# Hybrid block: gated spatial mixing, chunked linear recurrence, output projection, cross-attention

A Trainium2 kernel in Tile, and a series of changes to it. Each change is traced through the code, then its result is given.

The kernel projects 1024 tokens, runs a spatial gating part, then a chunked recurrence with decay in pool `rw`, and ends with the output projection and, in pool `tail`, cross-attention. The recurrence covers eight halves (four head pairs, two halves of 512 tokens each), and each half has eight chunks of 64. For each half the generators `elementwise`, `grams`, `turn` and `solve` prepare operands, `serial` carries the state through the chunks in 24 steps, and `outputs` and `finish` add the part inside a chunk, normalise and store to `y_scr`. `drive` interleaves these generators with steps of the `dense` generator, window by window, on a model clock `t`; TensorE keeps this code order under `tc.manual_schedule`. Tile derives the semaphores from the order in which the code reads and writes each tile, so a reader emitted before its writer is not made to wait for it.

## The inputs

The reference program's inputs, by name, type and shape:

~~~text
x: float32 [1, 1024, 1024]
mem: float32 [1, 256, 1024]
ln_mix_g: float32 [1, 1024]
w_in: float32 [1, 1024, 3712]
sgu_ln_g: float32 [1, 512]
sgu_ln_b: float32 [1, 512]
sgu_ws: float32 [1, 4, 128, 128]
sgu_bs: float32 [1, 4, 128]
sgu_out_g: float32 [1, 512]
rw_mu: float32 [1, 2176]
rw_w0: float32 [1, 512]
rw_w2: float32 [1, 64, 512]
rw_a0: float32 [1, 512]
rw_a2: float32 [1, 64, 512]
rw_k_k: float32 [1, 512]
rw_k_a: float32 [1, 512]
rw_r_k: float32 [1, 8, 64]
rw_gn_g: float32 [1, 512]
rw_gn_b: float32 [1, 512]
w_out: float32 [1, 1024, 1024]
ln_x_g: float32 [1, 1024]
ln_mem_g: float32 [1, 1024]
w_q: float32 [1, 1024, 1024]
w_kv: float32 [1, 1024, 2048]
w_o: float32 [1, 1024, 1024]
ln_f_g: float32 [1024]
~~~

## The kernel

This version passes the check below. Parts that the changes do not touch are left out, as marked.

~~~python
from contextlib import ExitStack, nullcontext
import math
from itertools import chain
import concourse.bass as bass
import concourse.tile as tile
from concourse import mybir
from concourse._compat import with_exitstack
F32 = mybir.dt.float32
F32R = mybir.dt.float32r
AF = mybir.ActivationFunctionType
ALU = mybir.AluOpType
AX = mybir.AxisListType
PSUM = bass.MemoryType.PSUM
DRAM = bass.MemoryType.DRAM
P = 128
T = 1024
KT = 8
HT = 512
C = 64
NC = HT // C
NPAIR = 4
LOGA = math.exp(-0.5)
SHIFT = 19.4
W_RAW = 3
QC = 4
NRA = 3
W_Y1 = (0.0, 0.02)
W_G = (0.0, 0.13)
W_T0 = (0.28, 0.40)
W_Y0 = (0.56, 0.58)
W_T1 = (0.60, 0.70)
W_S = (0.72, 1.0)
W_E = (0.30, 0.98)
W_F = (0.08, 0.36)
D_BIG = 0.685
D_STEP = 0.235
D_HOP = (1.2, 0.95, 1.3)
D_G = (1.55, 0, 1.55, 0, 0)
D_T = (0.23, 0.46)
D_E = (1.0, 0, 0.8, 0.46, 0, 0, 0.87)
D_Y = (0.85,)
D_S = (1.3, 1.3, 2.2, 1.3)
D_F = (0, 0, 0.46)
N_PROJ = (14, 28, 36)
W_HL = 3
N_KV = (11, 14)
N_AHEAD = 3
N_X = 3
P_RAW = 4
P_HL = 2
LAG = 2
W_KF = (0, 0.858)
W_VF = (0.5, 1.1)
W_TH = (0.454, 0.7)
W_TP = (0.874, 0.894)
W_X0 = (0.072, 1.092)
W_X1 = (0.0, 1.0)
CST = {}
# ... lines 59 to 64 left out
CST_W = _o
CST_1 = CST["id16"][0]
VEC = {}
# ... lines 68 to 72 left out
VEC_W = _o
@with_exitstack
def tile_hybrid_block(ctx: ExitStack, tc: tile.TileContext, x, xT, mem, memT, cst_d, vec_d, w_sv, w_blk, w2_d, a2_d,
                      wsT_d, bs_d, w_out_d, w_qT_d, w_kv_d, w_o_d, lnf_d, out):
    nc = tc.nc
    const = ctx.enter_context(tc.tile_pool(name="const", bufs=1))
    big = ctx.enter_context(tc.tile_pool(name="big", bufs=1))
    wp = ctx.enter_context(tc.tile_pool(name="wp", bufs=1))
    psA = ctx.enter_context(tc.tile_pool(name="psA", bufs=3, space=PSUM))
    psB = ctx.enter_context(tc.tile_pool(name="psB", bufs=1, space=PSUM))
    psC = ctx.enter_context(tc.tile_pool(name="psC", bufs=1, space=PSUM))
    dram = ctx.enter_context(tc.tile_pool(name="dram", bufs=1, space=DRAM))
    def mm_ps():
        return psA.tile([P, 512], F32, name="mm")
    def co_ps():
        return psB.tile([P, 512], F32, name="co", bufs=2)
    def cb_ps():
        return psB.tile([P, 512], F32, name="cb")
    def ce_ps():
        return psB.tile([P, 512], F32, name="co", bufs=2)
    cst = const.tile([P, CST_1], F32, name="cst")
    vec = const.tile([P, VEC_W], F32, name="vec")
    nc.sync.dma_start(out=vec, in_=vec_d)
    def cs_(n):
        o, w = CST[n]
        return cst[:, o:o + w]
    def vc(n, i):
        o, _ = VEC[n]
        return vec[:, o + i:o + i + 1]
    def vcs(n):
        o, w = VEC[n]
        return vec[:, o:o + w]
    ident = cs_("ident")
    ones = cs_("ones")
    mhalf = const.tile([P, 16], F32, name="mhalf")
    nc.gpsimd.memset(mhalf, -0.5)
    shiftp = const.tile([P, 2], F32, name="shiftp")
    nc.gpsimd.memset(shiftp[:, 0:1], SHIFT)
    nc.gpsimd.memset(shiftp[:, 1:2], -SHIFT)
    warm = const.tile([P, 1], F32, name="warm")
    nc.scalar.activation(out=warm, in_=shiftp[:, 0:1], func=AF.Square)
    der = const.tile([P, 17 + 7 * 4], F32, name="der")
# ... lines 115 to 120 left out
    s_r = const.tile([P, 8], F32, name="s_r")
    mr = const.tile([P, 2], F32, name="mr")
    mbc = const.tile([P, 256], F32, name="mbc")
    y_scr = dram.tile([KT, P, T], F32, name="y_scr")
    kv_scr = dram.tile([16, P, 256], F32, name="kv_scr")
    def rsqrt_small(dst, src, scale, eps, pool):
        n = src.shape[-1] if len(src.shape) == 2 else None
        t = pool.tile([P, 16], F32, name="rs_t")[:, 0:n]
        nc.vector.tensor_scalar(out=t, in0=src, scalar1=scale, scalar2=eps, op0=ALU.mult, op1=ALU.add)
        nc.gpsimd.tensor_tensor(out=dst, in0=t, in1=mhalf[:, 0:n], op=ALU.pow)
    def split(hi, lo, src, eng=None):
        nc.scalar.copy(out=hi, in_=src)
        (eng or nc.vector).tensor_tensor(out=lo, in0=src, in1=hi.bitcast(F32), op=ALU.subtract)
    def fetch(src, shape):
        raw = wp.tile(shape, F32, name="w_raw", bufs=W_RAW)
        nc.sync.dma_start(out=raw, in_=src)
        return raw
    def halves(raw, shape, eng=None):
        hi = wp.tile(shape, F32R, name="w_hi", bufs=W_HL)
        lo = wp.tile(shape, F32R, name="w_lo", bufs=W_HL)
        split(hi, lo, raw, eng)
        return hi, lo
    def load_split(src, shape, eng=None):
        return halves(fetch(src, shape), shape, eng)
    def load_blk(src, eng=None):
        return [load_split(src[:, 4 * g:4 * g + 4, :], [P, 4, P], eng) for g in range(2)]
    def mm3(ps, lh, ll, rh, rl, first, last):
        nc.tensor.matmul(ps, lh, rh, start=first, stop=False)
        nc.tensor.matmul(ps, lh, rl, start=False, stop=False)
        nc.tensor.matmul(ps, ll, rh, start=False, stop=last)
    def col_sum(st, i, src):
        for j in range(2):
            nc.tensor.matmul(st[64 * j:64 * j + 64, 2 * i:2 * i + 2], src[:, 64 * j:64 * j + 64], ones[:, 0:2],
                             start=True, stop=True)
    def col_rstd(r, st, n, scale, eps, pool):
        rsqrt_small(r, st[:, 0:2 * n:2], scale, eps, pool)
    def bcast_cols(r, n, ps, pool):
        bc = pool.tile([P, 4, P], F32, name="st_bc")
        nc.scalar.copy(out=bc[:, 0:n, :], in_=r.unsqueeze(2).broadcast_to([P, n, P]))
        for i in range(n):
            nc.tensor.transpose(out=ps[:, i * P:(i + 1) * P], in_=bc[:, i, :], identity=ident)
    xh = [big.tile([P, T], F32R, name=f"xh{k}", tag=f"big0{k}") for k in range(KT)]
    xl = [big.tile([P, T], F32R, name=f"xl{k}", tag=f"big1{k}") for k in range(KT)]
    def weave(streams):
        order = sorted((lo + (hi - lo) * (i + 0.5) / max(n, 1), j)
                       for j, (g, n, lo, hi) in enumerate(streams) for i in range(n))
        for _, j in order:
            next(streams[j][0], None)
    def drain(g):
        for _ in g:
            pass
    sgv = ctx.enter_context(ExitStack())
    sv_p = sgv.enter_context(tc.tile_pool(name="sgv", bufs=1))
    vh = sv_p.tile([P, KT, 512], F32R, name="vh")
    vl = sv_p.tile([P, KT, 512], F32R, name="vl")
    vn = sv_p.tile([P, 8, 512], F32, name="vn")
    def v_tile(i):
# ... lines 178 to 183 left out
        vg = sv_p.tile([P, 512], F32, name="vg", bufs=2)
        nc.scalar.activation(out=vg, in_=ps, func=AF.Gelu)
        st = sv_p.tile([P, 6], F32, name="bst", bufs=2)
        mv = sv_p.tile([P, 2], F32, name="bmv", bufs=2)
        nc.vector.bn_stats(out=st, in_=vg)
        nc.vector.bn_aggr(out=mv, in_=st)
        rs = sv_p.tile([P, 1], F32, name="brs", bufs=2)
# ... lines 191 to 194 left out
    with tc.tile_pool(name="pre", bufs=1) as pre:
        mh = pre.tile([P, KT, 256], F32R, name="mh")
        ml = pre.tile([P, KT, 256], F32R, name="ml")
        def p_fetch(b, g):
            if g == 0:
                return fetch(w_kv_d[b][:, 0:4, :], [P, 4, P])
            raw = pre.tile([P, 4, P], F32, name="p_raw", bufs=P_RAW)
            nc.sync.dma_start(out=raw, in_=w_kv_d[b][:, 4:8, :])
            return raw
        def p_halves(raw, g):
            if g == 0:
                return halves(raw, [P, 4, P])
            hi = pre.tile([P, 4, P], F32R, name="p_hi", bufs=P_HL)
            lo = pre.tile([P, 4, P], F32R, name="p_lo", bufs=P_HL)
            split(hi, lo, raw)
            return hi, lo
        xr = [[None] * 4, [None] * 4]
        def x_load(h, k2):
            xr[h][k2] = t = pre.tile([P, 2, HT], F32, name=f"xr{h}{k2}", tag=f"xr{k2}")
            nc.sync.dma_start(out=t, in_=xT[:, 2 * k2:2 * k2 + 2, h * HT:(h + 1) * HT])
        mraw = [pre.tile([P, 4, 256], F32, name=f"mraw{g}", tag=f"xr{2 + g}") for g in range(2)]
        raws = []
        for g in range(2):
            for i in range(2):
                nc.sync.dma_start(out=mraw[g][:, 2 * i:2 * i + 2, :], in_=memT[:, 4 * g + 2 * i:4 * g + 2 * i + 2, :])
                if i == 0:
                    raw = wp.tile([P, 4, P], F32, name="w_raw", bufs=W_RAW)
# ... lines 222 to 256 left out
        def kv_evac(b):
            ps = pend[b]
            pend[b] = kv = pre.tile([P, 256], F32, name="kv", bufs=3)
            nc.scalar.copy(out=kv, in_=ps[:, 0:256])
        def kv_store(b):
            nc.sync.dma_start(out=kv_scr[b], in_=pend.pop(b))
        def x_half(h):
            ts = slice(h * HT, (h + 1) * HT)
            acc = []
            for k2 in range(4):
                sq = pre.tile([P, 2, HT], F32, name="sq", bufs=3)
# ... lines 268 to 280 left out
            xs = pre.tile([P, 4], F32, name="xs")
# ... lines 282 to 294 left out
        def v_weights():
            for k in range(KT):
                split(vh[:, k, :], vl[:, k, :], fetch(w_sv[:, k, :], [P, 512]))
                yield
# ... lines 299 to 325 left out
    def z_block(b, evac):
        for _ in z_gen(b, evac):
            pass
    with tc.tile_pool(name="sgu", bufs=1) as sg_p:
        mst = sg_p.tile([P, 2], F32, name="mst")
        for i in range(2):
            mt = sg_p.tile([P, T], F32, name="ut", bufs=2)
# ... lines 333 to 342 left out
        wsm = sg_p.tile([P, 4, P], F32, name="wsm")
        nc.sync.dma_start(out=wsm, in_=wsT_d)
        nc.vector.tensor_tensor(out=wsm, in0=wsm, in1=cs_("causal").unsqueeze(1).broadcast_to([P, 4, P]), op=ALU.mult)
        bsb = sg_p.tile([P, 4, P], F32, name="bsb")
# ... lines 347 to 352 left out
        acc = sg_p.tile([P, T], F32, name="acc")
        for j in range(4):
            ut = sg_p.tile([P, T], F32, name="ut", bufs=2)
            q = sg_p.tile([P, T], F32, name="q", bufs=2)
            sg = sg_p.tile([P, T], F32, name="sg", bufs=2)
            def u_evac(h, ps, ut=ut):
                nc.scalar.activation(out=ut[:, h * HT:(h + 1) * HT], in_=ps, func=AF.Gelu)
            def g_evac(h, ps, sg=sg):
                th = sg_p.tile([P, HT], F32, name="gth", bufs=2)
                nc.scalar.activation(out=th, in_=ps, func=AF.Tanh, scale=0.5)
                nc.vector.scalar_tensor_tensor(out=sg[:, h * HT:(h + 1) * HT], in0=th, scalar=1.0, in1=ps,
                                               op0=ALU.add, op1=ALU.mult)
            z_block(j, u_evac)
            z_block(4 + j, g_evac)
            for h in range(2):
# ... lines 368 to 380 left out
                else:
                    sq = sg_p.tile([P, HT], F32, name="ssq", bufs=2)
# ... lines 383 to 392 left out
    with tc.tile_pool(name="rw", bufs=1) as rw:
        cst2 = rw.tile([P, CST_W - CST_1], F32, name="cst2")
# ... lines 395 to 397 left out
        st_d = [rw.tile([P, P], F32, name=f"stdiag{i}") for i in range(2)]
        ab_d = [rw.tile([P, P], F32, name=f"abdiag{i}") for i in range(2)]
        z_buf = [rw.tile([P, NC, C], F32, name=f"zz{i}") for i in range(2)]
        for t in st_d + ab_d + z_buf:
            nc.gpsimd.memset(t, 0.0)
        nt_scr = [dram.tile([2, 2, QC, C + 1, C], F32, name=f"nt_scr{i}") for i in range(2)]
        t_img = [dram.tile([2, 2, QC, C + 1, C], F32, name=f"t_img{i}") for i in range(2)]
        zero = rw.tile([P, 520], F32, name="zero", tag="E")
# ... lines 406 to 408 left out
        def diag(d):
            return bass.AP(tensor=d.tensor, offset=d.offset, ap=[[16 * C + 16, 64], [C, 16], [1, 16]])
        whi = [rw.tile([P, 512], F32R, name=f"whi{i}") for i in range(2)]
        wlo = [rw.tile([P, 512], F32R, name=f"wlo{i}") for i in range(2)]
        for i, wd in enumerate((w2_d, a2_d)):
            raw = rw.tile([P, 512], F32, name="lraw", tag="th1")
            nc.sync.dma_start(out=raw[0:64], in_=wd)
            nc.sync.dma_start(out=raw[64:128], in_=wd)
            nc.scalar.copy(out=whi[i], in_=raw)
            rows = slice(64 * i, 64 * i + 64)
            nc.gpsimd.memset(wlo[i][64 - 64 * i:128 - 64 * i].bitcast(F32), 0.0)
            nc.vector.tensor_tensor(out=wlo[i][rows], in0=raw[rows], in1=whi[i][rows].bitcast(F32), op=ALU.subtract)
        carry = {}
        def shift_evac(b, h, ps, dst):
            t1 = rw.tile([P, HT + 1], F32, name="t1")
            if h == 0:
                nc.gpsimd.memset(t1[:, 0:1], 0.0)
            else:
                nc.gpsimd.tensor_copy(out=t1[:, 0:1], in_=carry[b])
            nc.scalar.activation(out=t1[:, 1:HT + 1], in_=ps, func=AF.Copy, scale=vc("mu", b))
            if h == 0:
                carry[b] = rw.tile([P, 1], F32, name="carry", bufs=2)
                nc.gpsimd.tensor_copy(out=carry[b], in_=t1[:, HT:HT + 1])
            nc.vector.scalar_tensor_tensor(out=dst, in0=ps, scalar=d_mu[:, b:b + 1], in1=t1[:, 0:HT],
                                           op0=ALU.mult, op1=ALU.add)
        def gate(dst):
            th = rw.tile([P, HT], F32, name="gth", tag="t1")
            nc.scalar.activation(out=th, in_=dst, func=AF.Tanh, scale=0.5)
            nc.vector.scalar_tensor_tensor(out=dst, in0=th, scalar=1.0, in1=dst, op0=ALU.add, op1=ALU.mult)
        halves_u = [dict(p=i // 2, h=i % 2) for i in range(2 * NPAIR)]
        quarters = [dict(u=halves_u[i // 2]) for i in range(4 * NPAIR)]
        def z_evac(p, w):
            def ev(h, ps):
                u = halves_u[2 * p + h]
                u["rkvg"[w]] = dst = rw.tile([P, HT], F32, name="z" + "rkvg"[w], bufs=(5, 2, 3, 3)[w])
                shift_evac(1 + 4 * p + w, h, ps, dst)
                if w == 3:
                    gate(dst)
            return ev
        def z_stream(blocks, then):
            num = lambda pw: 9 + 4 * pw[0] + pw[1]
            nxt = load_blk(w_blk[num(blocks[0])])
            for n, pw in enumerate(blocks):
                cur, nxt, raws = nxt, [], []
                for h in range(2):
                    ps = mm_ps()
                    ts = slice(h * HT, (h + 1) * HT)
                    for kk in range(KT):
                        hi, lo = cur[kk // 4]
                        mm3(ps, hi[:, kk % 4, :], lo[:, kk % 4, :], xh[kk][:, ts], xl[kk][:, ts], kk == 0, kk == 7)
                        i = 8 * h + kk
                        if n + 1 < len(blocks):
                            if i in (1, 2):
                                raws.append(fetch(w_blk[num(blocks[n + 1])][:, 4 * i - 4:4 * i, :], [P, 4, P]))
                            if i in (8, 12):
                                nxt.append(halves(raws[len(nxt)], [P, 4, P]))
                        elif i == 12:
                            next(then)
                        if kk < 7:
# ... lines 468 to 470 left out
        zwa = rw.tile([P, T], F32, name="zwa", tag="bk")
        z_block(8, lambda h, ps: shift_evac(0, h, ps, zwa[:, h * HT:(h + 1) * HT]))
        lstk = []
        for i in range(2):
            f = rw.tile([64, T], F32, name="lf", tag="ra", bufs=NRA)
            stk = rw.tile([P, T], F32R, name=f"lstk{i}")
            if i == 0:
                nc.scalar.activation(out=f, in_=zwa[0:64], func=AF.Tanh)
            else:
                nc.scalar.copy(out=f, in_=zwa[64:128])
            rh, rl = slice(64 * i, 64 * i + 64), slice(64 - 64 * i, 128 - 64 * i)
            nc.scalar.copy(out=stk[rh], in_=f)
            src = zwa[64:128] if i else f
            nc.vector.tensor_tensor(out=stk[rl], in0=src, in1=stk[rh].bitcast(F32), op=ALU.subtract)
            lstk.append(stk)
        c3 = lambda t: t.rearrange("p (c t) -> p c t", t=C)
        flat = lambda t: t.rearrange("p c t -> p (c t)")
        R = (slice(0, 64), slice(64, 128))
        state = {"i": 0}
        def elementwise(u):
            p, h = u["p"], u["h"]
            r, k = u["r"], u["k"]
            ts = slice(h * HT, (h + 1) * HT)
            pc = slice(p * P, (p + 1) * P)
            if h == 0:
                rkb = rw.tile([P, P], F32, name="rkb")
# ... lines 497 to 500 left out
            for i in range(2):
# ... lines 502 to 504 left out
                t = rw.tile([P, HT], F32, name=f"th{i}")
# ... lines 506 to 509 left out
            nc.vector.tensor_scalar(out=thw, in0=thw, scalar1=0.5, scalar2=0.5, op0=ALU.mult, op1=ALU.add)
            cs = rw.tile([P, HT], F32, name="cs")
            nc.vector.tensor_tensor_scan(out=cs, data0=rmask, data1=thw, initial=0.0, op0=ALU.mult, op1=ALU.add)
            kk = rw.tile([P, HT], F32, name="kk", tag="kk")
            nc.scalar.activation(out=kk, in_=k, func=AF.Copy, scale=vc("k_k", p))
            sq = thw
            nc.scalar.activation(out=sq, in_=kk, func=AF.Square)
            yield
            E = rw.tile([P, NC, C + 1], F32, name="E")
            nc.gpsimd.memset(E[:, :, 0:1], math.exp(SHIFT))
            nc.scalar.activation(out=E[:, :, 1:C + 1], in_=c3(cs), func=AF.Exp, scale=-LOGA, bias=shiftp[:, 0:1])
            dc = rw.tile([P, NC], F32, name="dc", bufs=3)
# ... lines 522 to 529 left out
            dn = rw.tile([P, 8], F32, name="dn")
            nc.vector.tensor_scalar(out=dn, in0=n2[:, 0:8], scalar1=1e-24, scalar2=-2.0, op0=ALU.max, op1=ALU.mult)
            nc.vector.reciprocal(out=dn, in_=dn)
            yield
            ra = rw.tile([P, NC, 2, C], F32, name="ra", bufs=NRA)
            nc.vector.tensor_tensor(out=ra[:, :, 0, :], in0=c3(r), in1=E[:, :, 1:C + 1], op=ALU.mult)
            nc.vector.tensor_tensor(out=ra[:, :, 1, :], in0=c3(kk), in1=E[:, :, 0:C], op=ALU.mult)
            db = sq
            nc.scalar.copy(out=db.rearrange("p (i c) -> p i c", i=8), in_=dn.unsqueeze(2).broadcast_to([P, 8, 64]))
            dps = ce_ps()
            for i in range(4):
# ... lines 541 to 544 left out
            bk = rw.tile([P, NC, 2, C], F32, name="bk")
# ... lines 546 to 558 left out
        def grams(i):
            u = halves_u[i]
            ra, bk = u["ra"], u["bk"]
            m_r = cs_("mask_r").unsqueeze(1).broadcast_to([P, QC, C])
            m_a = cs_("mask_a").unsqueeze(1).broadcast_to([P, QC, C])
            ns, ti = nt_scr[i % 2], t_img[i % 2]
            for j in range(2):
                gr = rw.tile([P, QC, 2, C], F32, name="gr", bufs=4)
                an = rw.tile([P, QC, C], F32, name="an", bufs=2)
                nt1 = rw.tile([P, QC, C], F32, name="nt1", bufs=2)
                ak1 = rw.tile([P, QC, C], F32, name="ak1", bufs=2)
                pss = [co_ps().rearrange("p (c x t) -> p c x t", c=QC, x=2) for _ in range(2)]
                for c in range(QC):
                    cc = QC * j + c
                    for hh, x in ((0, 0), (1, 1), (0, 1), (1, 0)):
                        nc.tensor.matmul(pss[hh][R[x], c, :, :], bk[R[hh], cc, x, :], ra[R[hh], cc, :, :],
                                         start=True, stop=True)
                for hh in (1, 0):
                    ps = pss[hh]
                    if hh == 0:
                        nc.vector.tensor_tensor(out=an, in0=ps[:, :, 1, :], in1=m_a, op=ALU.mult)
                    else:
                        nc.vector.tensor_tensor(out=nt1[64:128], in0=ps[0:64, :, 1, :], in1=m_a[0:64], op=ALU.mult)
                        nc.vector.tensor_tensor(out=ak1[64:128], in0=ps[64:128, :, 1, :], in1=m_a[64:128], op=ALU.mult)
                    nc.sync.dma_start(out=ns[j, hh, :, 0:C, :].rearrange("c s t -> s c t"), in_=(an, nt1)[hh][R[hh]])
                    nc.vector.tensor_tensor(out=gr[:, :, hh, :], in0=ps[:, :, 0, :], in1=m_r, op=ALU.mult)
                    yield
                quarters[2 * i + j].update(gr=gr, ntl=(an, nt1), akl=(an, ak1))
                if j == 0:
                    L, X = [flat(t)[0:64].rearrange("p (s t) -> p s t", s=16) for t in (ak1, nt1)]
            nc.sync.dma_start(out=L, in_=diag(ns))
            nc.vector.tensor_tensor(out=X, in0=L.rearrange("p s t -> p t s"), in1=id16, op=ALU.add)
            for s in range(1, 15):
                m = 15 - s
                tmp = rw.tile([64, 56], F32, name="xtmp", bufs=2)[:, 0:m * s].rearrange("p (a b) -> p a b", a=m)
                nc.vector.tensor_tensor(out=tmp, in0=L[:, s, s + 1:16].unsqueeze(2).broadcast_to([64, m, s]),
                                        in1=X[:, s, 0:s].unsqueeze(1).broadcast_to([64, m, s]), op=ALU.mult)
                nc.vector.tensor_tensor(out=X[:, s + 1:16, 0:s], in0=X[:, s + 1:16, 0:s], in1=tmp, op=ALU.add)
            nc.sync.dma_start(out=diag(ti), in_=X)
            u["t16"] = t16 = rw.tile([P, NC, C], F32, name="t16")
            for j in range(2):
                for hh in range(2):
                    nc.sync.dma_start(out=t16[R[hh], QC * j:QC * j + QC, :],
                                      in_=ti[j, hh, :, 0:C, :].rearrange("c s t -> s c t"))
            yield
        def turn(n):
            q, u = quarters[n], quarters[n]["u"]
            bk, c0 = u["bk"], QC * (n % 2)
            avt = rw.tile([P, QC, P], F32, name="avt", bufs=3)
            bkt = rw.tile([P, QC, P], F32, name="bkt", bufs=3)
            ps = co_ps().rearrange("p (c x) -> p c x", c=4)
            for i in range(2):
                nc.tensor.transpose(out=ps[:, i, :], in_=u["v"][:, C * c0 + i * P:C * c0 + (i + 1) * P], identity=ident)
            for j in range(2):
                nc.scalar.copy(out=avt[64:128, j::2, :], in_=ps[R[j], 0:2, :])
            yield
            ps = co_ps().rearrange("p (c x) -> p c x", c=QC)
            for c in range(QC):
                nc.tensor.transpose(out=ps[:, c, :], in_=bk[:, c0 + c, :, :], identity=ident)
            nc.scalar.copy(out=bkt, in_=ps)
            q.update(avt=avt, bkt=bkt)
            yield
        def solve(i):
            u, qs = halves_u[i], quarters[2 * i:2 * i + 2]
            t16 = u["t16"]
            of = lambda key, hh, c, rows: qs[c // QC][key][hh][rows, c % QC, :]
            def pair_mm(ps, fl, fr):
                ps = ps.rearrange("p (c t) -> p c t", c=NC)
                for c in range(NC):
                    for hh in range(2):
                        nc.tensor.matmul(ps[R[hh], c, :], fl(hh, c), fr(hh, c), start=True, stop=True)
                return ps
            tt = rw.tile([P, NC, C], F32, name="tt", bufs=2)
            z1, z2 = z_buf
            odd = lambda t: t.rearrange("p c (b k) -> p c b k", b=2)[:, :, :, 0:16]
            akv = rw.tile([P, NC, C], F32, name="akv", bufs=2)
            mk = lambda m, w: cs_(m)[:, 0:w].unsqueeze(1).broadcast_to([P, NC, w])
            nc.vector.transpose(out=flat(tt), in_=flat(t16))
            ps = pair_mm(cb_ps(), lambda hh, c: of("ntl", hh, c, R[hh]), lambda hh, c: t16[R[hh], c, :])
            m16 = cs_("m16").rearrange("p (b k) -> p b k", b=2)[:, :, 0:16].unsqueeze(1).broadcast_to([P, NC, 2, 16])
            nc.vector.tensor_tensor(out=odd(z1), in0=odd(ps), in1=m16, op=ALU.mult)
            yield
            ps = pair_mm(cb_ps(), lambda hh, c: tt[R[hh], c, :], lambda hh, c: z1[R[hh], c, :])
            nc.vector.tensor_tensor(out=odd(t16), in0=odd(t16), in1=odd(ps), op=ALU.add)
            nc.vector.transpose(out=flat(tt), in_=flat(t16))
            yield
            ps = pair_mm(cb_ps(), lambda hh, c: of("ntl", hh, c, R[hh]), lambda hh, c: t16[R[hh], c, :])
            pa = pair_mm(co_ps(), lambda hh, c: of("akl", hh, c, R[1]), lambda hh, c: qs[c // QC]["avt"][R[1], c % QC, R[hh]])
            nc.vector.tensor_tensor(out=z2[:, :, 0:32], in0=ps[:, :, 0:32], in1=mk("m32", 32), op=ALU.mult)
            nc.scalar.copy(out=akv, in_=pa)
            yield
            ps = pair_mm(cb_ps(), lambda hh, c: z2[R[hh], c, :], lambda hh, c: tt[R[hh], c, :])
            nc.vector.tensor_tensor(out=tt[:, :, 32:64], in0=tt[:, :, 32:64], in1=ps[:, :, 32:64], op=ALU.add)
            u.update(tt=tt, akv=akv)
            yield
        def serial(i):
            u = halves_u[i]
            ra, dc, tt, akv = u["ra"], u["dc"], u["tt"], u["akv"]
            u["y"] = ytok = rw.tile([P, 4, P], F32, name="ytok", bufs=2)
            for c in range(NC):
                q = quarters[2 * i + c // QC]
                avt, bkt, cq = q["avt"], q["bkt"], c % QC
                first = i % 2 == 0 and c == 0
                last = i % 2 == 1 and c == NC - 1
                n = state["i"]
                state["i"] += 1
                dcc = dc[:, c:c + 1]
                s_old, s_new, ab = st_d[n % 2], st_d[(n + 1) % 2], ab_d[n % 2]
                us = psC.tile([P, 3, P], F32, name="us")
                yc = ytok[R[c % 2], c // 2, :]
                if first:
                    nc.gpsimd.memset(yc, 0.0)
                    for hh in range(2):
                        nc.vector.tensor_copy(out=ab[R[hh], R[hh]], in_=akv[R[hh], c, :])
                else:
                    nc.tensor.matmul(us[:, 0, :], ra[:, c, :, :], s_old, start=True, stop=True)
                    for hh in range(2):
                        nc.vector.tensor_tensor(out=ab[R[hh], R[hh]], in0=us[R[1], 0, R[hh]], in1=akv[R[hh], c, :],
                                                op=ALU.add)
                    if not last:
                        sd = rw.tile([P, P], F32, name="sd")
                        nc.scalar.activation(out=sd, in_=s_old, func=AF.Copy, scale=dcc)
                yield
                nc.tensor.matmul(us[:, 1, :], tt[:, c - c % 2:c - c % 2 + 2, :], ab, start=True, stop=True)
                nc.scalar.copy(out=avt[R[0], cq, :], in_=us[R[c % 2], 1, :])
                if not first:
                    nc.scalar.copy(out=yc, in_=us[R[0], 0, :])
                yield
                if not last:
                    nc.tensor.matmul(us[:, 2, :], bkt[:, cq, :], avt[:, cq, :], start=True, stop=True)
                    for h2 in R:
                        if first:
                            nc.vector.tensor_scalar(out=s_new[h2, h2], in0=us[h2, 2, h2], scalar1=dcc[h2],
                                                    scalar2=None, op0=ALU.mult)
                        else:
                            nc.vector.scalar_tensor_tensor(out=s_new[h2, h2], in0=us[h2, 2, h2], scalar=dcc[h2],
                                                           in1=sd[h2, h2], op0=ALU.mult, op1=ALU.add)
                yield
        def outputs(n):
            q, u = quarters[n], quarters[n]["u"]
            gr, avt = q["gr"], q["avt"]
            yps = psC.tile([P, 512], F32, name="yps")
            for c in range(QC):
                for hh in range(2):
                    o = P * (c // 2) + 64 * hh
                    nc.tensor.matmul(yps[R[c % 2], o:o + 64], gr[:, c, hh, :], avt[:, c, R[hh]], start=True, stop=True)
            yt = u["y"][:, 2 * (n % 2):2 * (n % 2) + 2, :]
            nc.vector.tensor_tensor(out=yt, in0=yt, in1=yps[:, 0:256].rearrange("p (c v) -> p c v", c=2), op=ALU.add)
            yield
        def finish(u):
            p, h, ytok = u["p"], u["h"], u["y"]
            ts = slice(h * HT, (h + 1) * HT)
            y8 = ytok.rearrange("p i (h v) -> p (i h) v", h=2)
            sm = rw.tile([P, 8], F32, name="gsm")
            nc.vector.tensor_reduce(out=sm, in_=y8, axis=AX.X, op=ALU.add)
            nc.vector.scalar_tensor_tensor(out=y8, in0=sm.unsqueeze(2).broadcast_to([P, 8, C]), scalar=-1.0 / C, in1=y8,
                                           op0=ALU.mult, op1=ALU.add)
            ysq = rw.tile([P, 8, C], F32, name="ysq", tag="kk")
            nc.scalar.activation(out=ysq, in_=y8, func=AF.Square)
            sv = rw.tile([P, 8], F32, name="gsv")
            nc.vector.tensor_reduce(out=sv, in_=ysq, axis=AX.X, op=ALU.add)
            rs = rw.tile([P, 8], F32, name="grs")
            rsqrt_small(rs, sv, 1.0 / C, 64e-5, rw)
            yield
            nc.vector.tensor_tensor(out=y8, in0=y8, in1=rs.unsqueeze(2).broadcast_to([P, 8, C]), op=ALU.mult)
            yield
            ps = psC.tile([P, 512], F32, name="yps")
            for i in range(4):
                nc.tensor.transpose(out=ps[:, i * P:(i + 1) * P], in_=ytok[:, i, :], identity=ident)
            yc = ysq.rearrange("p a b -> p (a b)")
            nc.scalar.activation(out=yc, in_=ps, func=AF.Identity, scale=d_gg[:, p:p + 1], bias=d_gb[:, p:p + 1])
            nc.vector.tensor_tensor(out=yc, in0=yc, in1=u["r"], op=ALU.add)
            nc.vector.tensor_tensor(out=yc, in0=yc, in1=u["g"], op=ALU.mult)
            nc.sync.dma_start(out=y_scr[4 + p][:, ts], in_=yc)
            done.add(2 * p + h)
            yield
# ... lines 735 to 737 left out
        def wo_part(j, k):
            g, nh = j // 2, j % 2
            wos[j, k] = wo = big.tile([P, 2, 512], F32R, name="wo", tag=f"big1{4 * nh + k}")
            split(wo[:, 0, :], wo[:, 1, :], fetch(w_out_d[:, 4 * g + k, nh * 512:nh * 512 + 512], [P, 512]))
        def out_proj(steps, ahead):
            def y_load(g, i):
                assert g == 0 or i // 4 + 6 in done
                ts = slice(i * P, (i + 1) * P)
                return load_split(y_scr[4 * g:4 * g + 4, :, ts].rearrange("k p t -> p k t"), [P, 4, P])
            if not h_all:
                for k in range(4):
                    wo_part(0, k)
            nxt = y_load(steps[0][0], steps[0][2])
            if not h_all:
                yield
                h_all.extend(big.tile([P, T], F32, name="h_all", tag=f"big0{i}") for i in range(8))
            for n, (g, nh, i) in enumerate(steps):
                j = 2 * g + nh
                ns = slice(nh * 512, nh * 512 + 512)
# ... lines 757 to 767 left out
                if g == 0:
                    nc.vector.scalar_tensor_tensor(out=hv, in0=ps, scalar=s_r[:, i:i + 1], in1=hv,
                                                   op0=ALU.mult, op1=ALU.add)
                else:
                    nc.vector.tensor_tensor(out=hv, in0=hv, in1=ps, op=ALU.add)
                if (g, nh, i) in ahead:
# ... lines 774 to 784 left out
        NH = 2 * NPAIR
        none = iter(())
        n_dense = {-2: 16, 5: 16 + N_PROJ[0], 6: N_PROJ[1], 7: N_PROJ[2]}
        def drive(steps, n_steps, others, n_big):
            total = n_big * D_BIG + n_steps * D_STEP + sum(sum(o[1]) for o in others)
            due = sorted(((lo + (hi - lo) * (i + 0.5) / len(d)) * total, j, c)
                         for j, (_, d, lo, hi, _) in enumerate(others) for i, c in enumerate(d))
            pace = 0.97 * total / (max(n_steps, 1) / 3 * (sum(D_HOP) + 3 * D_STEP))
            t = ready = goal = 0.0
            k = 0
            while k < n_steps or due or n_big:
                if k < n_steps and t >= ready:
                    next(steps, None)
                    t += D_STEP
                    goal += pace * (D_HOP[k % 3] + D_STEP)
                    ready = max(goal, t + D_HOP[k % 3])
                    k += 1
                elif due and due[0][0] <= t and k >= others[due[0][1]][4]:
                    _, j, c = due.pop(0)
                    next(others[j][0], None)
                    t += c
                elif n_big:
                    next(dense, None)
                    n_big -= 1
                    t += D_BIG
                else:
                    t = min(([ready] if k < n_steps else []) + [d[0] for d in due[:1] if d[0] > t])
        with tc.manual_schedule(engines={mybir.EngineType.PE}):
            for n in range(-2, NH):
                ok = lambda m: 0 <= m < NH
                others = [(g(), d, *w, k) for on, g, d, w, k in (
                    (ok(n - 1), lambda: outputs(2 * n - 1), D_Y, W_Y1, 0),
                    (ok(n + 1), lambda: grams(n + 1), D_G, W_G, 0),
                    (ok(n + 1), lambda: turn(2 * n + 2), D_T, W_T0, 0),
                    (ok(n), lambda: outputs(2 * n), D_Y, W_Y0, 12),
                    (ok(n + 1), lambda: turn(2 * n + 3), D_T, W_T1, 0),
                    (ok(n + 2), lambda: elementwise(halves_u[n + 2]), D_E, W_E, 0),
                    (ok(n + 1), lambda: solve(n + 1), D_S, W_S, 0),
                    (ok(n - 1), lambda: finish(halves_u[n - 1]), D_F, W_F, 0)) if on]
                steps = serial(n) if ok(n) else none
                drive(steps, 3 * NC if ok(n) else 0, others, n_dense.get(n, 32))
                for g, *_ in others:
                    drain(g)
                drain(steps)
            weave([(outputs(2 * NH - 1), 1, 0.0, 0.0), (finish(halves_u[-1]), 3, 0.1, 0.5), (dense, 8, 0.0, 1.0)])
        drain(dense)
    with tc.tile_pool(name="tail", bufs=1) as tl:
        kp_h = tl.tile([P, KT, T], F32R, name="kp_h")
        kp_l = tl.tile([P, KT, T], F32R, name="kp_l")
        ktt = [tl.tile([P, 2, 4, 256], F32R, name=f"ktt{i}", tag=f"vp{3 - i}") for i in range(2)]
        def k_fold():
            for hp in range(2):
# ... lines 837 to 841 left out
                for dt in range(KT):
                    if dt % 2 == 0:
                        raw = tl.tile([P, 2, 4, P], F32, name="pr", bufs=3)
                        nc.sync.dma_start(out=raw, in_=w_qT_d[dt:dt + 2, :, 4 * hp:4 * hp + 4, :].rearrange("a p k c -> p a k c"))
                    hi = tl.tile([P, 4, P], F32R, name="p_hi", bufs=2)
                    lo = tl.tile([P, 4, P], F32R, name="p_lo", bufs=2)
                    split(hi, lo, raw[:, dt % 2])
                    ps = mm_ps()
                    for hh in range(2):
                        for k in range(2):
                            kk = 2 * hh + k
                            mm3(ps[:, 256 * hh:256 * hh + 256], hi[:, kk, :], lo[:, kk, :], kth[:, kk, :], ktl[:, kk, :],
                                k == 0, k == 1)
                            if kk == 1:
# ... lines 856 to 862 left out
        lnf = tl.tile([P, T], F32, name="lnf", bufs=1)
        nc.sync.dma_start(out=lnf, in_=lnf_d.broadcast_to([P, T]))
        vp_h = [tl.tile([P, 2, T], F32R, name=f"vp_h{i}", tag=f"vp{i}") for i in range(4)]
        vp_l = [big.tile([P, T], F32R, name=f"vp_l{k}", tag=f"big1{k}") for k in range(KT)]
        def v_fold():
            for hd in range(4):
                vth = tl.tile([P, 2, 256], F32R, name="vth", tag="p_hi", bufs=2)
                vtl = tl.tile([P, 2, 256], F32R, name="vtl", tag="p_lo", bufs=2)
                split(vth, vtl, fetch(kv_scr[8 + 2 * hd:10 + 2 * hd].rearrange("b p m -> p b m"), [P, 2, 256]))
                for nh in range(2):
                    ns = slice(nh * 512, nh * 512 + 512)
                    whl = [load_split(w_o_d[:, 2 * hd + k, ns], [P, 512]) for k in range(2)]
                    for mt in range(2):
                        ps = mm_ps()
                        for k in range(2):
                            ms = slice(mt * P, mt * P + P)
                            mm3(ps, vth[:, k, ms], vtl[:, k, ms], whl[k][0], whl[k][1], k == 0, k == 1)
                            if k == 0:
                                yield
                        hi = vp_h[hd][:, mt, ns]
                        nc.scalar.activation(out=hi, in_=ps, func=AF.Copy, scale=mr[:, mt:mt + 1])
                        nc.vector.scalar_tensor_tensor(out=vp_l[2 * hd + mt][:, ns], in0=ps, scalar=mr[:, mt:mt + 1],
                                                       in1=hi.bitcast(F32), op0=ALU.mult, op1=ALU.subtract)
                        yield
        def row_rstd(src, junk, name):
            ss = tl.tile([P, 1], F32, name=name + "s", bufs=2)
            nc.scalar.activation(out=junk, in_=src, func=AF.Square, accum_out=ss)
            rs = tl.tile([P, 1], F32, name=name + "r", bufs=2)
            rsqrt_small(rs, ss, 1.0 / 1024, 1e-6, tl)
            return rs
        def transpose_split(src, pool, nh, nl, res):
            for g in range(2):
                ps = (co_ps, cb_ps)[g]()
                for k in range(4):
                    nc.tensor.transpose(out=ps[:, k * P:(k + 1) * P], in_=src[:, (4 * g + k) * P:(4 * g + k + 1) * P],
                                        identity=ident)
                hi = pool.tile([P, 512], F32R, name=nh, bufs=W_HL if pool is wp else 2)
                lo = pool.tile([P, 512], F32R, name=nl, bufs=W_HL if pool is wp else 2)
                split(hi, lo, ps, nc.vector)
                res += [(hi[:, k * P:(k + 1) * P], lo[:, k * P:(k + 1) * P]) for k in range(4)]
                yield
        def scores(i):
            hv = h_all[i]
            pr = tl.tile([P, T], F32, name="pr", bufs=3)
            rs = row_rstd(hv, pr, "h")
            sc = tl.tile([P, 1], F32, name="sc", bufs=2)
            nc.vector.tensor_scalar(out=sc, in0=rs, scalar1=1.0 / 16, scalar2=None, op0=ALU.mult)
            hT = hTs.pop(i)
            mx = tl.tile([P, 4], F32, name="mx", bufs=2)
            sm = tl.tile([P, 4], F32, name="sm", bufs=2)
            for nb in range(2):
# ... lines 914 to 919 left out
                m2 = mx[:, 2 * nb:2 * nb + 2]
                nc.vector.tensor_reduce(out=m2, in_=ps.rearrange("p (h m) -> p h m", h=2), axis=AX.X, op=ALU.max)
                nc.vector.tensor_scalar(out=m2, in0=m2, scalar1=sc, scalar2=-1.0, op0=ALU.mult, op1=ALU.mult)
                for hh in range(2):
# ... lines 924 to 933 left out
        def attend(i):
            hv = h_all[i]
            pT = pTs.pop(i)
            ss = tl.tile([P, 2], F32, name="fs", bufs=2)
            for nb in range(2):
# ... lines 939 to 945 left out
                junk = psC.tile([P, 512], F32, name="yps")
# ... lines 947 to 952 left out
            rs2 = tl.tile([P, 1], F32, name="fr", bufs=2)
# ... lines 954 to 963 left out
        def turn_h(i):
            hTs[i] = []
            return transpose_split(h_all[i], wp, "w_hi", "w_lo", hTs[i])
        def turn_p(i):
            pTs[i] = []
            return transpose_split(prs.pop(i), tl, "p_hi", "p_lo", pTs[i])
        def lead():
            for i in range(LAG):
                yield from turn_h(i)
                yield from scores(i)
# ... lines 974 to 985 left out
    def put(n, a):
        o, w = CST[n]
        c[:, o:o + w] = a
# ... lines 989 to 1003 left out
def kernel(**inputs):
# ... lines 1005 to 1010 left out
    def kmaj(w):
        return cont(w.reshape(-1, P, w.shape[1]).transpose(1, 0, 2))
    def blocks(w):
        n = w.shape[1] // P
        return cont(w.reshape(-1, P, n, P).transpose(2, 1, 0, 3))
# ... lines 1016 to 1027 left out
    def put(n, v):
        o, w = VEC[n]
        vec[:, o:o + w] = v
# ... lines 1031 to 1056 left out
    for n, v in ins.items():
        arrays[f"in_{n}"] = v
        args.append(nc.dram_tensor(f"in_{n}", v.shape, mybir.dt.from_np(v.dtype), kind="ExternalInput").ap())
    args.append(nc.dram_tensor("out_0", (T, T), F32, kind="ExternalOutput").ap())
# ... lines 1061 to 1065 left out
~~~

## The check

Each version is built for the chip and then run in the instruction-level simulator with its race detector on. The run must end, and the outputs must be finite and agree with the reference within bounds. A version can fail by a data race (a PSUM bank conflict among them), a semaphore race, a deadlock, NaN or inf, wrong values, a read of memory that it has not written, or a refusal by the build. The simulator fills memory that was never written with NaN and refuses most reads of bytes that still belong to an earlier tile. Tile gives a tile its slot at its first write; tiles of one tag take their slots in the order in which the code first writes them, while other ready work may be reordered; a deadlock over slots is found when the kernel is built.

## Change 1, to the kernel above

~~~diff
--- before.py
+++ after.py
@@ -681,8 +681,6 @@
                 yield
                 nc.tensor.matmul(us[:, 1, :], tt[:, c - c % 2:c - c % 2 + 2, :], ab, start=True, stop=True)
                 nc.scalar.copy(out=avt[R[0], cq, :], in_=us[R[c % 2], 1, :])
-                if not first:
-                    nc.scalar.copy(out=yc, in_=us[R[0], 0, :])
                 yield
                 if not last:
                     nc.tensor.matmul(us[:, 2, :], bkt[:, cq, :], avt[:, cq, :], start=True, stop=True)
~~~

The change removes from `serial` the ScalarE copy of `us[R[0], 0, :]` into `yc`, which ran for every chunk but the first of each head pair. Two things are to be checked: whether every element of `ytok` that `outputs` and `finish` read has been written by some other instruction, and whether the rows `R[0]` of `us[:, 0, :]` reach the output by another path wherever the result needs them.

`serial` writes `ytok` only where `first` holds: `nc.gpsimd.memset(yc, 0.0)` covers `ytok[R[0], 0, :]`, chunk 0 of an even half. For every other chunk `yc` is bound, but no instruction has it as `out`. `outputs(0)`, held until `serial(0)` has made twelve steps, takes `yt = u["y"][:, 2 * (n % 2):2 * (n % 2) + 2, :]`, which is chunks 0 to 3, and adds in place with `in0=yt`. One of the four chunks has been written. The other three are bytes that pool `rw` took over from pools closed before it, and they still belong to those pools' tiles. The VectorE add reads them, and the check refuses the read.

The matmul into `us[:, 0, :]` has `ra[:, c, :, :]` as its stationary operand: the 64 columns built from `r` give rows `R[0]`, the 64 built from `kk` give rows `R[1]`. `ab` takes `us[R[1], 0, R[hh]]`, and nothing left reads `R[0]`. The term that carries the state into the output is lost as well, a second fault that shows only in values, after the refused read.

Verdict: it reads memory that it has not written, or goes out of bounds.

Result: the version read memory that it had not written, or went out of bounds.

~~~text
RuntimeError: Attempt to read data for sbuf tensor ytok_2765 (id: 440) accessed memory that's potentially conflicting with
  - sq_879 (line 267, id: 174)
~~~

## Change 2, to the kernel above

~~~diff
--- before.py
+++ after.py
@@ -34,14 +34,14 @@
 W_F = (0.08, 0.36)
 D_BIG = 0.685
 D_STEP = 0.235
-D_HOP = (1.2, 0.95, 1.3)
+D_HOP = (1.45, 1.1, 1.5)
 D_G = (1.55, 0, 1.55, 0, 0)
 D_T = (0.23, 0.46)
 D_E = (1.0, 0, 0.8, 0.46, 0, 0, 0.87)
 D_Y = (0.85,)
 D_S = (1.3, 1.3, 2.2, 1.3)
 D_F = (0, 0, 0.46)
-N_PROJ = (14, 28, 36)
+N_PROJ = (14, 28, 28)
 W_HL = 3
 N_KV = (11, 14)
 N_AHEAD = 3
@@ -786,41 +786,38 @@
         none = iter(())
         n_dense = {-2: 16, 5: 16 + N_PROJ[0], 6: N_PROJ[1], 7: N_PROJ[2]}
         def drive(steps, n_steps, others, n_big):
-            total = n_big * D_BIG + n_steps * D_STEP + sum(sum(o[1]) for o in others)
+            total = n_big * D_BIG + n_steps * D_STEP + sum(sum(d) for _, d, _, _ in others)
             due = sorted(((lo + (hi - lo) * (i + 0.5) / len(d)) * total, j, c)
-                         for j, (_, d, lo, hi, _) in enumerate(others) for i, c in enumerate(d))
-            pace = 0.97 * total / (max(n_steps, 1) / 3 * (sum(D_HOP) + 3 * D_STEP))
-            t = ready = goal = 0.0
+                         for j, (_, d, lo, hi) in enumerate(others) for i, c in enumerate(d))
+            hop = max(1.0, (0.97 * total / max(n_steps, 1) - D_STEP) / (sum(D_HOP) / 3))
+            t = ready = 0.0
             k = 0
             while k < n_steps or due or n_big:
-                if k < n_steps and t >= ready:
+                if k < n_steps and (t >= ready or not (due or n_big)):
                     next(steps, None)
                     t += D_STEP
-                    goal += pace * (D_HOP[k % 3] + D_STEP)
-                    ready = max(goal, t + D_HOP[k % 3])
+                    ready = t + hop * D_HOP[k % 3]
                     k += 1
-                elif due and due[0][0] <= t and k >= others[due[0][1]][4]:
+                elif due and (due[0][0] <= t or not n_big):
                     _, j, c = due.pop(0)
                     next(others[j][0], None)
                     t += c
-                elif n_big:
+                else:
                     next(dense, None)
                     n_big -= 1
                     t += D_BIG
-                else:
-                    t = min(([ready] if k < n_steps else []) + [d[0] for d in due[:1] if d[0] > t])
         with tc.manual_schedule(engines={mybir.EngineType.PE}):
             for n in range(-2, NH):
                 ok = lambda m: 0 <= m < NH
-                others = [(g(), d, *w, k) for on, g, d, w, k in (
-                    (ok(n - 1), lambda: outputs(2 * n - 1), D_Y, W_Y1, 0),
-                    (ok(n + 1), lambda: grams(n + 1), D_G, W_G, 0),
-                    (ok(n + 1), lambda: turn(2 * n + 2), D_T, W_T0, 0),
-                    (ok(n), lambda: outputs(2 * n), D_Y, W_Y0, 12),
-                    (ok(n + 1), lambda: turn(2 * n + 3), D_T, W_T1, 0),
-                    (ok(n + 2), lambda: elementwise(halves_u[n + 2]), D_E, W_E, 0),
-                    (ok(n + 1), lambda: solve(n + 1), D_S, W_S, 0),
-                    (ok(n - 1), lambda: finish(halves_u[n - 1]), D_F, W_F, 0)) if on]
+                others = [(g(), d, *w) for on, g, d, w in (
+                    (ok(n - 1), lambda: outputs(2 * n - 1), D_Y, W_Y1),
+                    (ok(n + 1), lambda: grams(n + 1), D_G, W_G),
+                    (ok(n + 1), lambda: turn(2 * n + 2), D_T, W_T0),
+                    (ok(n), lambda: outputs(2 * n), D_Y, W_Y0),
+                    (ok(n + 1), lambda: turn(2 * n + 3), D_T, W_T1),
+                    (ok(n + 2), lambda: elementwise(halves_u[n + 2]), D_E, W_E),
+                    (ok(n + 1), lambda: solve(n + 1), D_S, W_S),
+                    (ok(n - 1), lambda: finish(halves_u[n - 1]), D_F, W_F)) if on]
                 steps = serial(n) if ok(n) else none
                 drive(steps, 3 * NC if ok(n) else 0, others, n_dense.get(n, 32))
                 for g, *_ in others:
~~~

The change rewrites the pacing in `drive`, drops the minimum step count attached to each helper, enlarges `D_HOP` and lowers the last `N_PROJ` entry. Two things are to be checked: whether `outputs(2 * n)` is issued only after `serial(n)` has written the `avt` and `ytok` chunks it reads, and whether each `y_load` with `g == 1` is issued only after `finish` has added its half to `done`.

`outputs(14)` in window 7 reads all 128 rows of `avt[:, c, R[hh]]` for c = 0 to 3. Rows `R[0]` of chunk 3 come from the eleventh step of `serial(7)`. Without the step count, only `t` orders the two. `total` is 28 × 0.685 + 24 × 0.235 + 2.16 = 26.98, `hop` is max(1.0, 0.63) = 1.0, and the entry is due at 0.57 × 26.98 = 15.38. `ready` restarts from `t`, and waits end on whole `dense` or helper steps, so the serial steps end at 0.235, 2.005, 3.61, 5.9, 8.19, 9.57, 11.86, 14.15 and 15.755. `ready` is then 17.255, so the next pass pops `outputs(14)` with `k` = 9.

Its matmuls precede the copy into `avt[R[0], cq, :]` for chunk 3. `turn(14)` wrote rows 64 to 127 only; with three slots, the other rows of chunk 3 still belong to the tile of `turn(11)`. The read is refused. Chunk 3 of `ytok` is missing too, but the add follows the matmuls.

At the second place `assert g == 0 or i // 4 + 6 in done` lets no `y_load` be emitted before its half is stored.

Verdict: it reads memory that it has not written, or goes out of bounds.

Result: the version read memory that it had not written, or went out of bounds.

~~~text
RuntimeError: Attempt to read data for sbuf tensor avt_6386 (id: 939) accessed memory that's potentially conflicting with
  - avt_5369 (line 607, id: 793)
~~~

## Change 3, to the kernel above

~~~diff
--- before.py
+++ after.py
@@ -808,7 +808,7 @@
                     n_big -= 1
                     t += D_BIG
                 else:
-                    t = min(([ready] if k < n_steps else []) + [d[0] for d in due[:1] if d[0] > t])
+                    t = min(([ready] if k < n_steps else []) + [d[0] for d in due[:1]])
         with tc.manual_schedule(engines={mybir.EngineType.PE}):
             for n in range(-2, NH):
                 ok = lambda m: 0 <= m < NH
~~~

The change drops the condition `d[0] > t` from the last branch of `drive`, so the new `t` is the minimum of `ready` and the first due time, whatever that time is. Two things are to be checked: whether every pass of the `while` loop makes progress towards its end, and whether the entry of `outputs(2 * n)`, held until `k` reaches 12, leaves the head of `due` in every window.

A pass reaches the last branch only with `n_big` at 0, no step ready, and `due` empty or its head either later than `t` or held by its step count. For no head or a later one, the old and new lists are equal: `t` rises to `ready` or to the head, and the next pass acts unless the head is held. A held head would differ, since `t` would be set to that head's own past time in every pass. Only `outputs(2 * n)` has a count above 0, so this needs `n_big` at 0 with `k` below 12.

Eleven waits precede the twelfth step. A wait of `t + D_HOP[k % 3]` takes at most two `dense` steps, as 1.3 < 2 × 0.685. Where `goal` is larger, all `dense` steps so far began before it. `pace` is at most 0.97 × 43.43 / 33.24 = 1.267, so `goal` after eleven steps is at most 1.267 × 15.085 = 19.12. Less eleven times 0.235, that admits 25 `dense` steps, and a mix of both kinds of wait admits no more. Windows with `serial` have 28 to 36, so the branch never meets a held head.

Verdict: it passes the check.

Result: the version passed the check.

## Change 4, to the kernel above

~~~diff
--- before.py
+++ after.py
@@ -41,7 +41,7 @@
 D_Y = (0.85,)
 D_S = (1.3, 1.3, 2.2, 1.3)
 D_F = (0, 0, 0.46)
-N_PROJ = (14, 28, 36)
+N_PROJ = (14, 28, 28)
 W_HL = 3
 N_KV = (11, 14)
 N_AHEAD = 3
~~~

The change lowers the last `N_PROJ` entry from 36 to 28, so `drive` takes eight fewer `dense` steps in the last window. Two things are to be checked: whether every `dense` step not taken there is still issued by `weave` or `drain(dense)` before the tail needs its result, and whether `drive` still advances to its end once `n_big` reaches zero sooner.

`n_dense` gives window 7 `N_PROJ[2]`, now 28 steps of the one generator `dense`. `weave` then takes eight through `(dense, 8, 0.0, 1.0)`, and `drain(dense)` takes all that remain, before pool `tail` opens. `y_load` also needs its half in `done`. `total` falls from 32.46 to 26.98, so the last entry of `finish(halves_u[6])` moves from 10.17 to 8.45; `pace` is below 1 either way, so `ready` stays `t + D_HOP[k % 3]`, and no more `dense` steps precede that entry. The third step of `finish(halves_u[-1])` stands at 0.433 in `weave`, behind three `dense` steps; 31 of them now precede it since window 7 began, where 39 did. No load moves ahead of its store.

With `n_big` at 0, a pass that finds nothing to do sets `t` to `ready` or to a head later than `t`. While `k` < 24, `ready` is in the list and above `t`. At `k` = 24 the count of 12 is met, so a remaining head is popped or is later than `t`. Each such pass is followed, at once or after one more such pass, by a step or a pop, and `drive` ends.

Verdict: it passes the check.

Result: the version passed the check.
